# A change to a kernel

A Trainium2 kernel in raw Bass. Each change is traced through the code before it is run; then its result is given, and at the end why.

## The inputs

From the reference program:

~~~python
D_MODEL = 1024
BATCH = 1
SEQ = 256
DEPTH = 1
N_META = 16
RMS_EPS = 1e-6
N_HEADS = 16
HEAD_DIM = 64
ATTN_WIDTH = N_HEADS * HEAD_DIM
ROT_DIM = HEAD_DIM // 4
ROPE_THETA = 500000.0
IDX_HEADS = 8
IDX_DIM = 64
IDX_ROT_DIM = IDX_DIM // 4
TOPK_KEYS_MAX = 256
Q_BLOCK = 128
SSM_INNER = 2 * D_MODEL
SSM_HEAD_DIM = 64
SSM_HEADS = SSM_INNER // SSM_HEAD_DIM
SSM_GROUPS = 4
SSM_STATE = 128
CONV_WIDTH = 4
CONV_CH = SSM_INNER + 2 * SSM_GROUPS * SSM_STATE
CHUNK = 128
N_EXPERTS = 32
TOP_K = 4
EXPERT_FF = D_MODEL
SWIGLU_LIMIT = 7.0
SWIGLU_ALPHA = 1.702
N_BRANCH = 2
IN_SPLITS = (ATTN_WIDTH, ATTN_WIDTH, ATTN_WIDTH, IDX_HEADS * IDX_DIM, IDX_DIM, IDX_HEADS, SSM_INNER, SSM_INNER, SSM_GROUPS * SSM_STATE, SSM_GROUPS * SSM_STATE, SSM_HEADS, N_BRANCH * D_MODEL)
IN_WIDTH = sum(IN_SPLITS)
kernel_name = "hybrid_dsa_ssd_moe_block"
_drawn_inputs = setup_inputs
def setup_inputs(seed: int = 0) -> dict:
    key = jax.random.key(seed)
    ks = jax.random.split(key, 21)
    def nrm(k, shape, scale):
        return jax.random.normal(k, shape, jnp.float32) * scale
    dt0 = jnp.exp(jax.random.uniform(ks[6], (DEPTH, SSM_HEADS), jnp.float32) * (math.log(0.1) - math.log(0.001)) + math.log(0.001))
    return {
        'x': nrm(ks[0], (BATCH, SEQ, D_MODEL), 1.0),
        'meta_tokens': nrm(ks[1], (N_META, D_MODEL), 1.0),
        'norm1_g': 1.0 + nrm(ks[2], (DEPTH, D_MODEL), 0.05),
        'w_in': nrm(ks[3], (DEPTH, D_MODEL, IN_WIDTH), D_MODEL ** -0.5),
        'conv_w': nrm(ks[4], (DEPTH, CONV_WIDTH, CONV_CH), CONV_WIDTH ** -0.5),
        'conv_b': nrm(ks[5], (DEPTH, CONV_CH), 0.02),
        'dt_bias': dt0 + jnp.log(-jnp.expm1(-dt0)),
        'a_log': jnp.log(jax.random.uniform(ks[7], (DEPTH, SSM_HEADS), jnp.float32, 1.0, 16.0)),
        'd_skip': 1.0 + nrm(ks[8], (DEPTH, SSM_HEADS), 0.1),
        'ssm_norm_g': 1.0 + nrm(ks[9], (DEPTH, SSM_INNER), 0.05),
        'w_o_attn': nrm(ks[10], (DEPTH, ATTN_WIDTH, D_MODEL), ATTN_WIDTH ** -0.5),
        'w_o_ssm': nrm(ks[11], (DEPTH, SSM_INNER, D_MODEL), SSM_INNER ** -0.5),
        'w_out': nrm(ks[12], (DEPTH, D_MODEL, D_MODEL), D_MODEL ** -0.5),
        'norm2_g': 1.0 + nrm(ks[13], (DEPTH, D_MODEL), 0.05),
        'w_router': nrm(ks[14], (DEPTH, D_MODEL, N_EXPERTS), D_MODEL ** -0.5),
        'b_router': nrm(ks[15], (DEPTH, N_EXPERTS), 0.01),
        'w_gate_up': nrm(ks[16], (DEPTH, N_EXPERTS, D_MODEL, 2 * EXPERT_FF), D_MODEL ** -0.5),
        'b_gate_up': nrm(ks[17], (DEPTH, N_EXPERTS, 2 * EXPERT_FF), 0.02),
        'w_down': nrm(ks[18], (DEPTH, N_EXPERTS, EXPERT_FF, D_MODEL), EXPERT_FF ** -0.5),
        'b_down': nrm(ks[19], (DEPTH, N_EXPERTS, D_MODEL), 0.02),
        'final_g': 1.0 + nrm(ks[20], (D_MODEL,), 0.05),
    }
def setup_inputs(seed=0):
    import zlib
    import numpy as np
    out = dict(_drawn_inputs(seed))
    spreads = {}
    factors = {'b_gate_up': 5.693, 'b_down': 6.619}
    for name, (base, spread) in spreads.items():
        noise = np.random.default_rng([zlib.crc32(name.encode()), seed]).standard_normal(out[name].shape)
        drawn = base * np.exp(spread * noise) if base else spread * noise
        out[name] = jnp.asarray(drawn.astype(out[name].dtype))
    for name, factor in factors.items():
        out[name] = (out[name] * factor).astype(out[name].dtype)
    return out
~~~

## The kernel

This version passes the check below. Parts that the changes do not touch are left out, as marked.

~~~python
import math
import numpy as np
import concourse.bass as bass
from concourse import mybir
F32 = mybir.dt.float32
BF16 = mybir.dt.bfloat16
I32 = mybir.dt.int32
U32 = mybir.dt.uint32
ALU = mybir.AluOpType
ACT = mybir.ActivationFunctionType
AX = mybir.AxisListType
P = 128
D = 1024
# ... lines 14 to 16 left out
RT = SEQ // P
KD = D // P
HEADS, HD = 16, 64
# ... lines 20 to 27 left out
GH = SSM_HEADS // GROUPS
CONV_W = 4
CONV_TILES = (SSM_INNER + 2 * GROUPS * P) // P
EXPERTS = 32
TOP_K = 4
# ... lines 33 to 36 left out
SLOTS = 64
OVERFLOW_MAX = SEQ * TOP_K // SLOTS
MASKED = -3.0e38
PICKED = -3.3e38
UNROUTED = 1000.0
# ... lines 42 to 47 left out
BLOCKS = (["S"] + [f"X{i}" for i in range(6)] + [f"Z{i}" for i in range(4)] + ["QI", "K0", "K1", "V0", "V1", "Q0", "Q1"]
          + ["G2", "G3"] + [f"OS{i}" for i in range(4)] + ["G0", "G1", "OA0", "OA1", "WO0", "WO1"])
GATE_ORDER = (2, 3, 0, 1)
PAIRS = HEADS // 2
# ... lines 52 to 59 left out
def constants():
    part = np.arange(P)[:, None]
    free = np.arange(P)[None, :]
    inv = np.exp(np.float32(-math.log(ROPE_THETA)) * np.arange(HALF, dtype=np.float32) / np.float32(HALF)).astype(np.float32)
    ang = np.arange(T_ALL, dtype=np.float32)[:, None] * inv[None, :]
    table = np.concatenate([np.cos(ang), np.sin(ang)], axis=1).astype(np.float32)
    rope = np.zeros((P, 3, ROT), np.float32)
    rope[:, 0] = table[N_META:N_META + P]
    rope[:, 1] = table[N_META + P:]
    rope[:N_META, 2] = table[:N_META]
    block = np.arange(1, 4)[:, None]
    parts = {
# ... lines 72 to 78 stand in the diff
        "row_expert": part % EXPERTS,
        "rope": rope.reshape(P, -1),
        "codes": np.tile((EXPERTS * block + np.arange(EXPERTS)[None, :]).reshape(1, -1), (P, 1)),
        "thresholds": np.tile((SLOTS * block + 0 * np.arange(EXPERTS)[None, :]).reshape(1, -1), (P, 1)),
        "turns": np.tile(np.arange(OVERFLOW_MAX), (P, 1)),
# ... lines 84 to 88 left out
    return np.concatenate([a.astype(np.float32) for a in parts.values()], axis=1), where
def build(nc, x, x_t, cols_in, heads_in, w_small, w_blocks, w_router, b_router, w_gate_up, b_gate_up, w_down, b_down, final_g, out):
# ... lines 91 to 98 left out
    ident, tri_le, tri_lt, ones = cst("ident"), cst("tri_le"), cst("tri_lt"), mem("ones", P)[:, :]
    slots = cst("slots").rearrange("p (b s) -> p b s", b=4)
# ... lines 101 to 103 left out
    hrow = mem("hrow", RT * D)[:, :].rearrange("p (t d) -> p t d", t=RT)
# ... lines 105 to 126 left out
    def split(ap, a):
        return ap.rearrange("p (a b) -> p a b", a=a)
# ... lines 129 to 186 left out
    hn2 = split(carve(RT * D), RT)
# ... lines 188 to 192 left out
    logit, dense_w, routed, posm = (split(carve(2 * EXPERTS), 2) for _ in range(4))
    v8, idxf, e4, w4 = (split(carve(16), 2) for _ in range(4))
    idx8 = split(mem("idx8", 16, U32)[:, :], 2)
    pick = split(carve(2 * 4 * EXPERTS), 2)
    dwT = split(carve(2 * P), 2)
    rstat = carve(16)
# ... lines 199 to 204 left out
    xe_flat = hnT.rearrange("p k t -> p (k t)")[:, 0:512]
# ... lines 206 to 213 left out
    act, actT, xrow = upc, sig, y_sb
# ... lines 215 to 231 left out
    PS = nc.alloc_psum_tensor("ps", [P, 8, 512], F32)
    def bank(i):
        return PS[:, i, :]
# ... lines 235 to 276 left out
    sq2, rstd2, hn2_ok, hn2T_ps = sem("sq2"), sem("rstd2"), sem("hn2_ok"), sem("hn2T_ps")
    logit_ps, negv_ok, e4_ok, dense_ok, route_ps, route_ok = (sem(n) for n in (
        "logit_ps", "negv_ok", "e4_ok", "dense_ok", "route_ps", "route_ok"))
    routed_ok = sem("routed_ok")
    dwT_ok = sem("dwT_ok")
# ... lines 282 to 286 left out
    h2T_dve, h2T_act, wr_ok, count_ok = sem("h2T_dve"), sem("h2T_act"), sem("wr_ok"), sem("count_ok")
    hot_ok, bias_ps, xrow_ps2, xrow_sb, selw_ok = (sem(n) for n in ("hot_ok", "bias_ps", "xrow_ps2", "xrow_sb", "selw_ok"))
    sel_ok, selT_ps, selT_ok, xe_ps, xe_ok, gu_ps, gmin_ok, upc_ok, upg_ok, sig_ok, act_ok = (sem(n) for n in (
# ... lines 290 to 303 left out
    with block:
        @block.sync
        def _(sp):
# ... lines 307 to 329 left out
            for n, name in enumerate(BLOCKS):
# ... lines 331 to 339 left out
                if name == "WO0":
                    sp.wait_ge(pv_ps, PAIRS)
# ... lines 342 to 350 left out
                if name == "Q0":
                    sp.wait_ge(arg_ok, 3 * GROUPS)
                    sp.dma_start(hrow, x[0].rearrange("(t p) d -> p t d", p=P)).then_inc(hrow_in, 16)
# ... lines 354 to 365 left out
            def load_expert(u, e, peeled=False):
# ... lines 367 to 370 left out
                for kind, parts, load, freed, counts in (("gu", GU_PARTS, load_gate_up, gu_free, KD), ("dn", DN_PARTS, load_down, dn_free, 4)):
                    per = KD // parts
                    for i in range(parts):
# ... lines 374 to 381 left out
                        for n, part in enumerate(halves):
                            sp.wait_ge(freed, (u - ago) * counts + counts * (part[-1] + 1) // KD)
# ... lines 384 to 403 left out
            sp.wait_ge(hn2_ok, RT)
# ... lines 405 to 429 left out
        def _(pool):
# ... lines 431 to 433 left out
            for i in range(3):
# ... lines 435 to 437 left out
                pool.tensor_tensor(bias_raw, bias_raw, bias_part16, ALU.subtract).then_inc(bias_part, 1)
# ... lines 439 to 441 left out
            def add_squares(g):
                pool.wait_ge(ysq_ok, g + 1)
                pool.tensor_tensor(y_square[:, 0:512], y_square[:, 0:512], y_square[:, 512:1024], ALU.add).then_inc(ysq_sum, 1)
                pool.wait_ge(ysq_sum, 2 * g + 1)
                pool.tensor_tensor(y_square[:, 0:256], y_square[:, 0:256], y_square[:, 256:512], ALU.add).then_inc(ysq_sum, 1)
# ... lines 447 to 459 left out
        def _(pe):
            def turn(dst, src):
                return pe.transpose(dst, src, ident[0:src.shape[0], 0:src.shape[0]])
# ... lines 463 to 474 left out
            for j in range(CONV_TILES):
# ... lines 476 to 489 left out
                if j == 0:
                    pe.wait_ge(sums_ok, 4)
                    pe.matmul(bank(0)[:, 0:T_ALL], ones, squares[0][:, 0:T_ALL], start=True, stop=True).then_inc(sums_ps, 1)
# ... lines 493 to 512 left out
            def group_sums(g):
                pe.wait_ge(ysq_sum, 2 * g + 2)
                pe.wait_ge(xrow_ok, 3 * min(g + 2, GROUPS))
                pe.matmul(bank(4)[:, 0:SEQ], ones, y_square[:, 0:SEQ], start=True, stop=True).then_inc(gsum_ps, 1)
# ... lines 517 to 677 left out
            def filler(n):
                if n < 2:
                    pe.wait_ge(turn_ok, 3 + KD)
                    gate(n)
                elif n < 4:
                    pe.wait_ge(gate_ok, n - 1)
                    gate(n)
                elif n < 12:
                    if n < 6:
                        pe.wait_ge(gate_ok, n - 1)
                    elif 8 <= n < 10:
                        pe.wait_ge(os_ok, n - 7)
                    ssm_out(n - 4)
                else:
                    if n < 14:
                        pe.wait_ge(os_ok, n - 9)
                    else:
                        pe.wait_ge(gate_ok, n - 9)
                    gate(n - 8)
# ... lines 697 to 706 left out
            def turn_probs(p):
# ... lines 708 to 711 left out
                for o in range(2):
                    pe.wait_ge(prob_ok, 2 * p + o + 1)
                    pr = prob[:, (2 * p + o) % 4]
                    turn(bank(2 + o)[0:32, 384:512], pr[:, 0:32])
                    turn(bank(4 + p % 2)[0:32, 256 + P * o:384 + P * o], pr[:, 144:176])
                    for i, c in enumerate((16, 160, 288)):
                        mm = turn(bank(2 + o)[:, at(i)], pr[:, c:c + P])
# ... lines 719 to 729 left out
                mm.then_inc(pv_ps, 1)
            filler(0)
            pe.wait_ge(rope_ok, 6)
# ... lines 733 to 747 stand in the diff
                if t:
                    pe.wait_ge(gate_ok, 7 + c)
                for k in range(KD):
# ... lines 751 to 753 left out
            def turn_u(t):
                pe.wait_ge(u_ok, 2 * t + 2)
                for k in range(KD):
                    mm = turn(bank(2 * t + k // 4)[:, at(k % 4)], gates[:, t, P * k:P * k + P])
                mm.then_inc(uT_ps, 1)
            pe.wait_ge(attnT_ok, PAIRS)
# ... lines 760 to 773 left out
            def turn_rows(t, cs):
                pe.wait_ge(h2_ok, 2 * t + cs[-1] + 1)
                for c in cs:
                    for i in range(4):
                        k = 4 * c + i
                        mm = turn(bank(4 + 2 * t + c)[:, P * i:P * i + P], hrow[:, t, P * k:P * k + P])
# ... lines 780 to 790 left out
            def open_sum(t, c):
                return pe.matmul(bank(2 * t + c), ident, hrow[:, t, 512 * c:512 * c + 512], start=True, stop=False, skip_group_check=True)
# ... lines 793 to 805 left out
            open_sum(0, 0)
            router(1, 1)
            open_sum(0, 1)
# ... lines 809 to 821 stand in the diff
            def keep_warm(n, width=512):
                for i in range(n):
                    pe.matmul(bank(6)[:, 0:width], ident, cst("slots")[:, 0:width], start=True, stop=True)
            def down_bias(quarters):
                if quarters:
                    pe.wait_ge(bdn_in, 16)
                for n in quarters:
                    t, c = n // 2, n % 2
                    pe.matmul(bank(n), dwT[0:EXPERTS, t, :], bdn[0:EXPERTS, 512 * c:512 * c + 512],
                              start=False, stop=False, skip_group_check=True)
            quarters = [(b, a) for b in range(2) for a in range(2)]
            def gather(u):
                pe.wait_ge(hn2_ok, 2)
                pe.wait_ge(sel_ok, u + 1)
                for t in range(RT):
                    for c in range(2):
# ... lines 838 to 850 stand in the diff
                                   bias_parts[0:96, FF * b + 512 * a:FF * b + 512 * a + 512], start=True, stop=False)
                mm.then_inc(bias_ps, 1)
            def part_of(u, kind, i, peeled):
                if isinstance(u, int) and (u, kind, i) in held:
# ... lines 855 to 858 left out
                if isinstance(u, int) and u == FINE and part == (GU_PARTS if kind == "gu" else DN_PARTS) - 1 and 2 * (i % len(whole)) >= len(whole):
                    pe.wait_ge(late_half[kind], 16)
                    return None
                skipped = sum(whole <= set(parts) for e, parts in HELD.items() if not isinstance(u, int) or e < u) if peeled else 0
                more = 0 if isinstance(u, int) and u == 0 else 16 * 3 if kind == "dn" or part == 0 else 16
                pe.wait_ge((gu_in if kind == "gu" else dn_in)[part], (u - skipped) * 16 + 32 + more)
                return None
            def gate_up(u, peeled):
                for k in range(KD):
                    w = part_of(u, "gu", k, peeled)
                    w = w[0] if w else gu_chunk[k]
                    for b, a in quarters:
                        mm = pe.matmul(bank(4 + b)[64 * a:64 * a + 64, :], xe[:, 2 * (k % 4) + k // 4, :],
                                       w[:, FF * b + 512 * a:FF * b + 512 * a + 512], start=False, stop=(k == KD - 1))
                    mm.then_inc(gu_free, 1)
            def turn_selection(u):
                pe.wait_ge(selw_ok, u + 1)
                for t in range(RT):
                    mm = turn(bank(7)[:, P * t:P * t + P], selw[:, t, :])
                mm.then_inc(selT_ps, 1)
            def turn_act(u):
                pe.wait_ge(act_ok, u + 1)
                for j in range(4):
                    mm = turn(bank(4)[:, P * j:P * j + P], act[:, P * j:P * j + P])
                mm.then_inc(actT_ps, 1)
            def down(u, peeled):
                pe.wait_ge(actT_ok, u + 1)
                pe.wait_ge(selT_ok, u + 1)
                for kk in range(KD):
# ... lines 888 to 890 left out
                    for c in range(2):
                        mm = pe.matmul(bank(7)[64 * c:64 * c + 64, :], actT[:, P * j + SLOTS * a:P * j + SLOTS * a + SLOTS],
# ... lines 893 to 895 left out
            def scatter(done):
                pe.wait_ge(ysb_ok, done)
                for t in range(RT):
                    for c in range(2):
                        mm = pe.matmul(bank(2 * t + c), selT[64 * c:64 * c + 64, P * t:P * t + P], y_sb[64 * c:64 * c + 64, :],
                                       start=False, stop=False, skip_group_check=True)
                    mm.then_inc(scat_ps if t else scat_top_ps, 1)
            def prepare(u):
                gather(u)
                turn_tokens(u)
                start_bias(u)
            def unit(u, ahead, peeled=False, owed=True, biases=()):
# ... lines 908 to 914 left out
                else:
                    keep_warm(2)
                turn_act(u)
                if ahead:
                    turn_tokens(u + 1)
                else:
                    keep_warm(1, P)
                down(u, peeled)
# ... lines 923 to 936 stand in the diff
            unit(BIASED, True, biases=range(2))
            unit(BIASED + 1, True, biases=range(2, 4))
            with pe.Fori(BIASED + 2, LOOPED) as u:
# ... lines 940 to 950 left out
        def _(act_e):
            chain = [0]
            def link(ins):
                chain[0] += 1
                ins.then_inc(act_chain, 1)
                act_e.wait_ge(act_chain, chain[0])
            def act_f(o, i, f, **kw):
                return nc.scalar.activation(o, i, f, **kw)
            def copy(o, i):
                return nc.scalar.activation(o, i, ACT.Copy)
            act_e.wait_ge(zeroed, 3)
            act_f(stat[:, 9:10], stat[:, 8:9], ACT.Sqrt)
            for i in range(2):
                act_e.wait_ge(x_in[i], 16)
                act_f(squares[i], xT[:, 4 * i:4 * i + 4, :].rearrange("p k t -> p (k t)"), ACT.Square).then_inc(sq1, 1)
            act_e.wait_ge(sums_ps, 1)
            act_f(rstd_row, bank(0)[:, 0:T_ALL], ACT.Sqrt, scale=1.0 / D, bias=stat[:, 8:9]).then_inc(root1, 1)
# ... lines 968 to 971 left out
            link(act_f(dt_e, dt_n, ACT.Exp))
            act_e.wait_ge(vec_in, 16)
            act_f(ea_log, bc[:, 1, :], ACT.Exp)
            act_f(dt_l, dt_e, ACT.Ln, bias=ones[:, 0:1]).then_inc(dt_act, 1)
            for j in range(CONV_TILES):
                act_e.wait_ge(conv_ok, j + 1)
                act_f(xbcT[:, j, :], conv_acc[:, j % 3, :], ACT.Silu, bias=convb_col[j]).then_inc(xbc_ok, 1)
# ... lines 979 to 984 left out
                if j == 11:
                    act_e.wait_ge(acs_ps, 1)
                    copy(acs.rearrange("p a b -> p (a b)"), bank(0)[:, 0:128]).then_inc(dt_act, 1)
                    act_f(neg_acs.rearrange("p a b -> p (a b)"), bank(0)[:, 0:64], ACT.Copy, scale=-1.0)
# ... lines 989 to 991 left out
            def decay_exp(g, rows, first, last):
# ... lines 993 to 1008 left out
            def squared(g):
# ... lines 1010 to 1012 left out
                act_f(y_square, yT.rearrange("p j t -> p (j t)"), ACT.Square).then_inc(ysq_ok, 1)
            def rooted(g):
                act_e.wait_ge(gsum_ps, g + 1)
                act_e.wait_ge(*((ssmT_ok, 4 * g) if g else (sums_out, 16)))
                act_f(rstd_y, bank(4)[:, 0:SEQ], ACT.Sqrt, scale=1.0 / 512, bias=stat[:, 8:9]).then_inc(groot_ok, 1)
            for g in range(GROUPS):
# ... lines 1019 to 1031 left out
                for hf in range(2):
# ... lines 1033 to 1035 left out
                    act_f(gated[:, 512 * hf:512 * hf + 512], bank(6 + hf), ACT.Tanh, scale=0.5).then_inc(tanh_ok, 1)
# ... lines 1037 to 1046 left out
            def relu(n, banks, width):
# ... lines 1048 to 1050 left out
                act_f(split(relu_b[:, n % 2, 0:2 * width], 2), PS[:, banks:banks + 2, 0:width], ACT.Relu, scale=HD ** -0.5).then_inc(relu_ok, 1)
# ... lines 1052 to 1089 left out
            def gate_tanh(n):
                b, t = GATE_ORDER[n // 2], n % 2
                act_e.wait_ge(gate_ps, n + 1)
                act_f(gates[:, t, 512 * b:512 * b + 512], bank(6 + t), ACT.Tanh, scale=0.5).then_inc(gate_ok, 1)
            def filled(n):
                if n < 4:
                    gate_tanh(n)
                elif n >= 12:
                    gate_tanh(n - 8)
            def head_exp(h):
# ... lines 1100 to 1103 left out
                act_f(pr[:, 0:144], s[:, 0:144], ACT.Exp, scale=HD ** -0.5, bias=st[:, 2:3], accum_out=st[:, 4:5])
                act_f(pr[:, 144:416], s[:, 144:416], ACT.Exp, scale=HD ** -0.5, bias=st[:, 3:4], accum_out=st[:, 5:6]).then_inc(exp_s_ok, 1)
            def attn_copy(p):
                act_e.wait_ge(pv_ps, p + 1)
                copy(attnT[:, p, :], bank(4 + p % 2)[:, 0:SEQ]).then_inc(attnT_ok, 1)
            filled(0)
            queries_turned(2)
# ... lines 1111 to 1121 stand in the diff
                    act_e.wait_ge(pT_ps, 2 * p + o + 1)
                    if o:
# ... lines 1124 to 1130 stand in the diff
                copy(uT[:, 0:4, P * t:P * t + P], split(bank(2 * t), 4)).then_inc(uT_act, 1)
            def square(t, c):
                act_e.wait_ge(h2_ok, 2 * t + c + 1)
                act_f(junk[2 * t + c], hrow[:, t, 512 * c:512 * c + 512], ACT.Square, accum_out=rstat[:, 2 * t + c:2 * t + c + 1]).then_inc(sq2, 1)
# ... lines 1135 to 1137 left out
            act_f(stat[:, 10:11], stat[:, 8:9], ACT.Sqrt)
# ... lines 1139 to 1142 left out
            square(1, 1)
            rows_turned(1)
            act_e.wait_ge(rstd2, 1)
            act_f(rstat[:, 6:8], rstat[:, 6:8], ACT.Sqrt, scale=1.0 / D, bias=stat[:, 8:9]).then_inc(rstd2, 1)
# ... lines 1147 to 1157 stand in the diff
                copy(xrow, bank(6)).then_inc(xrow_sb, 1)
            def unit(u, ahead, last=False):
                act_e.wait_ge(selT_ps, u + 1)
                act_e.wait_ge(scat_ps, u + 1)
                copy(selT, bank(7)[:, 0:256]).then_inc(selT_ok, 1)
                act_e.wait_ge(gmin_ok, u + 1)
                act_f(sig, gmin, ACT.Sigmoid, scale=ALPHA).then_inc(sig_ok, 1)
                if ahead:
                    tokens_out(u + 1)
                act_e.wait_ge(actT_ps, u + 1)
                copy(actT, bank(4)).then_inc(actT_ok, 1)
                if not last:
# ... lines 1170 to 1176 stand in the diff
            for u in range(LOOPED, EXPERTS):
                unit(u, u < EXPERTS - 1, last=u == EXPERTS - 1)
            act_e.wait_ge(route_ok, 1)
            over = act_e.value_load(n_over[0:1, 0:1], min_val=0, max_val=OVERFLOW_MAX)
# ... lines 1181 to 1185 left out
            act_f(stat[:, 13:14], stat[:, 8:9], ACT.Sqrt)
            for t in range(RT):
                act_e.wait_ge(*((scat_ps, EXPERTS + 1) if t else (scat_top_ps, EXPERTS)))
                act_f(junk2[t], PS[:, 2 * t:2 * t + 2, :], ACT.Square, accum_out=rstat[:, t:t + 1]).then_inc(sq3, 1)
                act_e.wait_ge(sq3, t + 1)
                act_f(rstat[:, 2 + t:3 + t], rstat[:, t:t + 1], ACT.Sqrt, scale=1.0 / D, bias=stat[:, 8:9]).then_inc(root3, 1)
        @block.vector
        def _(dve):
            V = nc.vector
            chain = [0]
            def link(ins):
                chain[0] += 1
                ins.then_inc(dve_chain, 1)
                dve.wait_ge(dve_chain, chain[0])
            V.memset(small_t[:, 208:312], 0.0).then_inc(zeroed, 1)
            V.memset(stat[:, 8:9], EPS).then_inc(zeroed, 1)
            V.memset(ones, 1.0).then_inc(zeroed, 1)
# ... lines 1203 to 1208 left out
            for n in (4, 2, 1):
                other = squares[1][:, 0:4 * T_ALL] if n == 4 else squares[0][:, n * T_ALL:2 * n * T_ALL]
                V.tensor_tensor(squares[0][:, 0:n * T_ALL], squares[0][:, 0:n * T_ALL], other, ALU.add).then_inc(sums_ok, 2 if n == 1 else 1)
# ... lines 1212 to 1214 left out
            V.reciprocal(rstd_row, rstd_row).then_inc(rstd1, 1)
# ... lines 1216 to 1219 left out
            def conv(j):
# ... lines 1221 to 1224 left out
                if j < RAW:
                    link(V.tensor_tensor(unscaled[:, j, :], ps[:, 0:T_ALL], rstd_row, ALU.mult))
                    ps = unscaled[:, j, :]
                link(V.tensor_scalar(ca, ps[:, 0:T_ALL], conv_col[3][j], None, ALU.mult))
                for back in range(1, CONV_W):
                    i = V.scalar_tensor_tensor(out=ca[:, back:], in0=ps[:, 0:T_ALL - back], scalar=conv_col[3 - back][j],
                                               in1=ca[:, back:], op0=ALU.mult, op1=ALU.add)
                    if back < CONV_W - 1:
                        link(i)
                i.then_inc(conv_ok, 1)
            def decay_args(g, n):
                hs = slice(GH * g, GH * g + GH)
                rows, first, last, col = ((0, 0, 4, 0), (1, 0, GH, P), (0, 4, GH, 0))[n]
# ... lines 1238 to 1245 left out
            for j in range(CONV_TILES):
# ... lines 1247 to 1252 left out
                if j == RAW + 1:
                    dve.wait_ge(dt_act, 1)
                    V.scalar_tensor_tensor(out=dtv, in0=dt_x, scalar=0.0, in1=dt_l, op0=ALU.max, op1=ALU.add).then_inc(dt_dve, 1)
# ... lines 1256 to 1258 left out
                if j == 14:
                    dve.wait_ge(dt_act, 2)
                    V.tensor_tensor(to_end[0:32, :], acs[0:32, 3, :], acs[0:32, 2, :], ALU.subtract).then_inc(dt_dve, 1)
                if j in (21, 22, 23):
                    decay_args(0, j - 21)
            def decay_products(g):
                dve.wait_ge(cb_ps, g + 1)
                V.tensor_tensor(split(cb[:, 0:4 * P], 2)[:, :, 0:P], split(bank(3), 2)[:, :, 0:P],
                                tri_le.unsqueeze(1).broadcast_to([P, 2, P]), ALU.mult).then_inc(cb_masked, 1)
# ... lines 1268 to 1270 left out
                for n, (d, c, width) in enumerate(((decay0[:, 0:4, :], cb[:, 0:SEQ], SEQ), (decay1, cb[:, SEQ:SEQ + P], P),
                                                   (decay_meta, cb[:, 3 * P:3 * P + SEQ], SEQ), (decay0[:, 4:GH, :], cb[:, 0:SEQ], SEQ))):
                    dve.wait_ge(exp_ok, 4 * g + n + 1)
                    V.tensor_tensor(d, d, c.unsqueeze(1).broadcast_to([P, d.shape[1], width]), ALU.mult).then_inc(decay_ok, 1)
            def gate_z(g, hf):
                dve.wait_ge(tanh_ok, 2 * g + hf + 1)
                v = gated[:, 512 * hf:512 * hf + 512]
                V.scalar_tensor_tensor(out=v, in0=v, scalar=1.0, in1=bank(6 + hf), op0=ALU.add, op1=ALU.mult).then_inc(z_used, 1)
            def y_sum(g):
# ... lines 1280 to 1282 left out
                for j in range(4):
                    V.scalar_tensor_tensor(out=yT[:, j, :], in0=xbcT[:, 4 * g + j, N_META:T_ALL], scalar=skip_col[4 * g + j],
                                           in1=bank(j % 2)[:, SEQ * (j // 2):SEQ * (j // 2) + SEQ], op0=ALU.mult, op1=ALU.add).then_inc(y_read, 1)
# ... lines 1286 to 1307 left out
            def rope(v, tiles, n_heads, tab):
# ... lines 1309 to 1318 left out
                V.tensor_tensor(b, tmp[2], tmp[3], ALU.add).then_inc(rope_ok, 1)
# ... lines 1320 to 1328 left out
            def add_index_heads(n, t, heads_of):
                keys = P * (t + 1)
                dve.wait_ge(relu_ok, n + 1)
                for i in heads_of:
                    for o in range(2):
                        w = small[:, t, 64 + 2 * i + o:65 + 2 * i + o]
                        first = 512 * o + keys * (i - heads_of[0])
# ... lines 1336 to 1349 left out
            for t in range(RT):
# ... lines 1351 to 1353 left out
                link(V.tensor_tensor(work[:, t, keys - P:keys], score[:, t, keys - P:keys], cst("causal_neg"), ALU.add))
            for r in range(TOPK_KEYS // 8):
# ... lines 1356 to 1358 left out
                link(j)
# ... lines 1360 to 1362 left out
                link(j)
# ... lines 1364 to 1369 left out
            link(j)
            for t in range(RT):
                j = V.tensor_tensor(am[t][:, P * t:P * t + P], am[t][:, P * t:P * t + P], cst("causal"), ALU.mult)
            link(j)
            for t in range(RT):
                j = V.tensor_scalar(am[t], am[t], 1.0, 1.0e30, ALU.subtract, ALU.mult)
# ... lines 1376 to 1384 left out
            def head_scores(h):
# ... lines 1386 to 1389 left out
                link(V.tensor_tensor(s, bank(h % 2)[:, 0:416], amask, ALU.add))
                V.tensor_reduce(st[:, 0:1], s[:, 0:144], AX.X, ALU.max)
                link(V.tensor_reduce(st[:, 1:2], s[:, 144:416], AX.X, ALU.max))
                V.tensor_scalar(st[:, 2:4], st[:, 0:2], -(HD ** -0.5), None, ALU.mult).then_inc(s_ok, 1)
            def head_norm(h):
                dve.wait_ge(exp_s_ok, h + 1)
                st, pr = head_stat[:, h % 4], prob[:, h % 4]
                link(V.reciprocal(st[:, 6:8], st[:, 4:6]))
                V.tensor_scalar(pr[:, 0:144], pr[:, 0:144], st[:, 6:7], None, ALU.mult)
                V.tensor_scalar(pr[:, 144:416], pr[:, 144:416], st[:, 7:8], None, ALU.mult).then_inc(prob_ok, 1)
            def gated_ssm(t, c):
                dve.wait_ge(os_ps, 4 * c + t + 3)
                g = gates[:, t, D + 512 * c:D + 512 * c + 512]
                V.scalar_tensor_tensor(out=g, in0=g, scalar=1.0, in1=bank(6 + t), op0=ALU.add, op1=ALU.mult).then_inc(os_ok, 1)
            head_scores(0)
            head_scores(1)
            for p in range(PAIRS):
                head_norm(2 * p)
                head_norm(2 * p + 1)
# ... lines 1409 to 1417 stand in the diff
                for c in range(2):
                    g, s1 = (gates[:, t, at + 512 * c:at + 512 * c + 512] for at in (0, D))
                    dve.wait_ge(gate_ok, 8)
                    dve.wait_ge(oa_ps, 2 * t + c + 1)
                    link(V.scalar_tensor_tensor(out=g, in0=g, scalar=1.0, in1=bank(4 + 2 * t + c), op0=ALU.add, op1=ALU.mult))
                    dve.wait_ge(os_ok, 4)
                    V.tensor_tensor(g, g, s1, ALU.add).then_inc(u_ok, 1)
# ... lines 1425 to 1429 left out
            def residual(t, c):
                dve.wait_ge(hrow_in, 16)
                dve.wait_ge(wo_ps, 2 * t + c + 1)
                h = hrow[:, t, 512 * c:512 * c + 512]
                V.scalar_tensor_tensor(out=h, in0=bank(2 * t + c), scalar=0.5, in1=h, op0=ALU.mult, op1=ALU.add).then_inc(h2_ok, 1)
# ... lines 1435 to 1438 left out
            V.tensor_tensor(w_r, w_r, g2_cols.unsqueeze(2).broadcast_to([P, KD, EXPERTS]), ALU.mult).then_inc(wr_ok, 1)
# ... lines 1440 to 1446 left out
            V.tensor_tensor(rstat[:, 6:8], rstat[:, 0:4:2], rstat[:, 1:4:2], ALU.add).then_inc(rstd2, 1)
            dve.wait_ge(rstd2, 2)
            V.reciprocal(rstat[:, 6:8], rstat[:, 6:8]).then_inc(rstd2, 1)
            dve.wait_ge(rstd2, 3)
            dve.wait_ge(logit_ps, 2)
            for t in range(RT):
                j = V.scalar_tensor_tensor(out=logit[:, t, :], in0=bank(4 + 2 * t)[:, 0:EXPERTS], scalar=rstat[:, 6 + t:7 + t],
                                           in1=br_bc, op0=ALU.mult, op1=ALU.add)
            link(j)
# ... lines 1456 to 1462 stand in the diff
            link(V.tensor_copy(idxf, idx8))
            pick4 = pick.rearrange("p t (i e) -> p t i e", i=TOP_K)
# ... lines 1465 to 1480 stand in the diff
                for t in range(RT):
                    j = V.tensor_scalar(sel[:, t, :], slot_ids(b)[:, 0:SLOTS], posm[:, t, bass.ds(e, 1)], None, ALU.is_equal)
# ... lines 1483 to 1491 stand in the diff
                for t in range(RT):
                    j = V.tensor_scalar(selw[:, t, :], slot_ids(b), posm[:, t, bass.ds(e, 1)], dense_w[:, t, bass.ds(e, 1)],
                                        ALU.is_equal, ALU.mult)
# ... lines 1495 to 1503 left out
                V.scalar_tensor_tensor(out=upc, in0=upc, scalar=1.0, in1=gmin, op0=ALU.add, op1=ALU.mult).then_inc(upg_ok, 1)
                dve.wait_ge(upg_ok, u + 1)
                dve.wait_ge(sig_ok, u + 1)
                V.tensor_tensor(act, upc, sig, ALU.mult).then_inc(act_ok, 1)
# ... lines 1508 to 1522 stand in the diff
                unit(u, u, None, u < EXPERTS - 1)
            dve.wait_ge(dn_free, EXPERTS * 4)
            V.tensor_copy(y_sb, bank(7)).then_inc(ysb_ok, 1)
            over = dve.value_load(n_over[0:1, 0:1], min_val=0, max_val=OVERFLOW_MAX)
            with dve.If(over > 0):
                link(V.tensor_tensor_scan(seq[0:1, :], ones[0:1, 0:96], flags[0:1, :], 0.0, ALU.mult, ALU.add))
                link(V.tensor_tensor(seq[0:1, :], seq[0:1, :], flags[0:1, :], ALU.mult))
                link(V.tensor_scalar(seq[0:1, :], seq[0:1, :], 1.0, None, ALU.subtract))
                link(V.tensor_tensor(one_hot[0:1], seq[0:1, :].unsqueeze(1).broadcast_to([1, OVERFLOW_MAX, 96]),
                                     cst("turns")[0:1, :].unsqueeze(2).broadcast_to([1, OVERFLOW_MAX, 96]), ALU.is_equal))
                link(V.tensor_tensor(one_hot[0:1], one_hot[0:1], cst("codes")[0:1, :].unsqueeze(1).broadcast_to([1, OVERFLOW_MAX, 96]), ALU.mult))
                link(V.tensor_reduce(codes_f[0:1, :], one_hot[0:1], AX.X, ALU.add))
                V.tensor_copy(codes[0:1, :], codes_f[0:1, :]).then_inc(codes_ok, 1)
                dve.wait_ge(codes_ok, 1)
                with dve.Fori(0, over) as j:
# ... lines 1538 to 1540 left out
                    tokens_in(jj + EXPERTS)
# ... lines 1542 to 1544 left out
            for t in range(RT):
                dve.wait_ge(root3, t + 1)
                V.reciprocal(rstat[:, 4 + t:5 + t], rstat[:, 2 + t:3 + t]).then_inc(rstd3, 1)
                dve.wait_ge(rstd3, t + 1)
                V.scalar_tensor_tensor(out=split(final[:, t, :], 2), in0=PS[:, 2 * t:2 * t + 2, :], scalar=rstat[:, 4 + t:5 + t],
                                       in1=split(gf_bc, 2), op0=ALU.mult, op1=ALU.mult).then_inc(out_ok, 1)
_INS = ["x", "x_t", "cols_in", "heads_in", "w_small", "w_blocks", "w_router", "b_router", "w_gate_up", "b_gate_up", "w_down", "b_down", "final_g"]
def laid_out(inputs):
    w_in = np.asarray(inputs["w_in"])[0].reshape(KD, P, -1)
    o_ssm, o_attn, w_out = (np.asarray(inputs[n])[0] for n in ("w_o_ssm", "w_o_attn", "w_out"))
    def block(name):
        i = int(name[-1]) if name[-1].isdigit() else 0
        if name[:2] == "OS":
            return o_ssm[D * (i % 2):D * (i % 2) + D].reshape(KD, P, -1)[:, :, 512 * (i // 2):512 * (i // 2) + 512]
        if name[:2] in ("OA", "WO"):
            return (o_attn if name[:2] == "OA" else w_out).reshape(KD, P, -1)[:, :, 512 * i:512 * i + 512]
        base = {"X": C_X, "Z": C_Z, "K": C_K, "V": C_V, "Q": C_Q, "G": C_GATE}[name[0]]
        at = C_QI if name == "QI" else base + 512 * i
        return w_in[:, :, at:at + 512]
    def rows(a):
        return a.transpose(1, 0, 2).reshape(P, -1)
    gate_up = np.asarray(inputs["w_gate_up"])[0].reshape(EXPERTS, GU_PARTS, KD // GU_PARTS, P, 2 * FF)
    down = np.asarray(inputs["w_down"])[0].reshape(EXPERTS, DN_PARTS, KD // DN_PARTS, P, D)
    seq = np.concatenate([np.asarray(inputs["meta_tokens"]), np.asarray(inputs["x"])[0]], axis=0)
    columns = [np.asarray(inputs[n])[0].reshape(-1, P).T for n in ("conv_w", "conv_b", "norm1_g", "ssm_norm_g", "norm2_g")]
    columns.append(np.repeat(np.asarray(inputs["d_skip"])[0], HD).reshape(-1, P).T)
    heads = np.concatenate([np.asarray(inputs[n])[0] for n in ("dt_bias", "a_log")])
    blocks = [rows(block(name)) for name in BLOCKS[1:]]
    blocks[0] = blocks[0].reshape(P, KD, 4, P).transpose(0, 2, 1, 3).reshape(P, SLOT)
    return {
        **inputs,
        "x_t": seq.T.reshape(2, 4, P, T_ALL).transpose(0, 2, 1, 3).reshape(2, P, 4 * T_ALL),
        "cols_in": np.concatenate(columns, axis=1),
        "heads_in": np.broadcast_to(heads, (P, 64)),
        "w_small": rows(np.concatenate([w_in[:, :, C_KI:C_KI + 72], w_in[:, :, C_DT:C_DT + 32]], axis=2)),
# ... lines 1580 to 1598 left out
~~~

## The check

Each version is built for the chip and then run in the instruction-level simulator with its race detector on. The run must end, and the outputs must be finite and agree with the reference within bounds. A version can fail by a data race, a semaphore race, a deadlock, NaN or inf, wrong values, a read of memory that it has not written, or a refusal by the build. The simulator fills memory that was never written with NaN and refuses most reads of bytes that still belong to an earlier tile.

## Change 1, to the kernel above

~~~diff
--- before.py
+++ after.py
@@ -72,7 +72,7 @@
         "ident": (part == free),
         "tri_le": (part <= free),
         "tri_lt": (part < free),
-        "slots": np.tile((SLOTS * np.arange(4)[:, None] + free % SLOTS).reshape(1, -1), (P, 1)),
+        "slots": np.tile((UNROUTED + SLOTS * np.arange(4)[:, None] + free % SLOTS).reshape(1, -1), (P, 1)),
         "causal": (free <= part),
         "causal_neg": np.where(free <= part, 0.0, MASKED),
         "experts": np.tile(np.arange(EXPERTS), (P, 1)),
@@ -733,15 +733,16 @@
             turn_queries(4)
             turn_queries(6)
             scores(0)
+            filler(1)
             for p in range(PAIRS):
                 if p + 1 < PAIRS:
                     scores(p + 1)
-                filler(p + 1)
+                filler(p + 2)
                 if p:
                     values(p - 1)
                 turn_probs(p)
             values(PAIRS - 1)
-            for n in range(PAIRS + 1, 2 * PAIRS):
+            for n in range(PAIRS + 2, 2 * PAIRS):
                 filler(n)
             def attn_out(t, c):
                 loaded(pe, f"OA{c}")
@@ -809,13 +810,11 @@
             open_sum(1, 0)
             open_sum(1, 1).then_inc(scat_ps, 1)
             pe.wait_ge(routed_ok, 1)
-            pe.matmul(bank(6)[:, 0:32], tri_lt, routed[:, 0, :], start=True, stop=True)
-            pe.matmul(bank(6)[:, 32:64], ones, routed[:, 0, :], start=True, stop=False)
-            pe.matmul(bank(6)[:, 32:64], tri_lt, routed[:, 1, :], start=False, stop=True).then_inc(route_ps, 1)
-            def counts():
-                for t in range(RT):
-                    pe.matmul(bank(4)[:, 0:32], ones, routed[:, t, :], start=(t == 0), stop=(t == 1))
+            pe.matmul(bank(7)[:, 0:64], tri_lt, routed.rearrange("p t e -> p (t e)"), start=True, stop=True)
+            pe.matmul(bank(7)[:, 32:64], ones, routed[:, 0, :], start=False, stop=True, skip_group_check=True).then_inc(route_ps, 1)
+            def turn_weights():
                 pe.wait_ge(dense_ok, 1)
+                pe.wait_ge(count_ok, 1)
                 for t in range(RT):
                     mm = turn(bank(7)[0:EXPERTS, P * t:P * t + P], dense_w[:, t, :])
                 mm.then_inc(route_ps, 1)
@@ -838,13 +837,14 @@
                         mm = pe.matmul(bank(6)[64 * c:64 * c + 64, :], sel[:, t, :], hn2[:, t, 512 * c:512 * c + 512],
                                        start=(t == 0), stop=(t == RT - 1))
                 mm.then_inc(xrow_ps2, 1)
-            def turn_tokens(u):
+            def turn_tokens(u, into=5):
                 pe.wait_ge(xrow_sb, u + 1)
                 for j in range(4):
-                    mm = turn(bank(5)[:, P * j:P * j + P], xrow[:, P * j:P * j + P])
+                    mm = turn(bank(into)[:, P * j:P * j + P], xrow[:, P * j:P * j + P])
                 mm.then_inc(xe_ps, 1)
-            def start_bias(u):
-                pe.wait_ge(xe_ok, u + 1)
+            def start_bias(u, first=False):
+                if not first:
+                    pe.wait_ge(xe_ok, u + 1)
                 pe.wait_ge(hot_ok, u + 1)
                 for b, a in quarters:
                     mm = pe.matmul(bank(4 + b)[64 * a:64 * a + 64, :], one_expert[0:96, :],
@@ -923,14 +923,14 @@
                 if ahead:
                     start_bias(u + 1)
             gather(0)
-            counts()
-            turn_tokens(0)
-            pe.wait_ge(xrow_sb, 1)
-            keep_warm(1)
             pe.wait_ge(bias_part, 6)
+            pe.matmul(bank(4)[:, 0:EXPERTS], ones, routed[:, 0, :], start=True, stop=False)
+            pe.matmul(bank(4)[:, 0:EXPERTS], ones, routed[:, 1, :], start=False, stop=True).then_inc(route_ps, 1)
+            turn_tokens(0, into=6)
             pe.wait_ge(count_ok, 1)
-            start_bias(0)
-            pe.wait_ge(dwT_ok, 1)
+            start_bias(0, first=True)
+            turn_weights()
+            pe.wait_ge(xe_ok, 1)
             unit(0, True, owed=False)
             with pe.Fori(1, BIASED) as u:
                 unit(u, True)
@@ -1111,11 +1111,12 @@
             queries_turned(3)
             head_exp(0)
             head_exp(1)
+            filled(1)
             for p in range(PAIRS):
                 if p + 1 < PAIRS:
                     head_exp(2 * p + 2)
                     head_exp(2 * p + 3)
-                filled(p + 1)
+                filled(p + 2)
                 if p:
                     attn_copy(p - 1)
                 for o in range(2):
@@ -1124,7 +1125,7 @@
                         copy(probT[0:N_META, :, 512:640], split(bank(4 + p % 2)[0:N_META, 256:512], 2))
                     copy(probT[:, o, 0:512], bank(2 + o)).then_inc(pT_ok, 1)
             attn_copy(PAIRS - 1)
-            for n in range(PAIRS + 1, 2 * PAIRS):
+            for n in range(PAIRS + 2, 2 * PAIRS):
                 filled(n)
             for t in range(RT):
                 act_e.wait_ge(uT_ps, t + 1)
@@ -1147,11 +1148,11 @@
             act_f(stat[:, 11:12], stat[:, 8:9], ACT.Exp)
             act_e.wait_ge(rstd2, 3)
             act_f(hn2[:, 0, :], hrow[:, 0, :], ACT.Copy, scale=rstat[:, 6:7]).then_inc(hn2_ok, 1)
+            act_f(hn2[:, 1, :], hrow[:, 1, :], ACT.Copy, scale=rstat[:, 7:8]).then_inc(hn2_ok, 1)
             act_e.wait_ge(negv_ok, 1)
             for t in range(RT):
                 i = act_f(e4[:, t, 0:4], v8[:, t, 0:4], ACT.Exp, bias=rstat[:, 8 + t:9 + t], accum_out=rstat[:, 10 + t:11 + t])
             i.then_inc(e4_ok, 1)
-            act_f(hn2[:, 1, :], hrow[:, 1, :], ACT.Copy, scale=rstat[:, 7:8]).then_inc(hn2_ok, 1)
             act_f(stat[:, 12:13], stat[:, 8:9], ACT.Sigmoid)
             def tokens_out(u):
                 act_e.wait_ge(xrow_ps2, u + 1)
@@ -1170,7 +1171,7 @@
                     act_e.wait_ge(dn_free, u * 4 + 4)
                     copy(y_sb, bank(7)).then_inc(ysb_ok, 1)
             tokens_out(0)
-            act_e.wait_ge(route_ps, 2)
+            act_e.wait_ge(route_ps, 3)
             copy(dwT[0:EXPERTS].rearrange("p a b -> p (a b)"), bank(7)[0:EXPERTS, 0:256]).then_inc(dwT_ok, 1)
             with act_e.Fori(0, LOOPED) as u:
                 unit(u, True)
@@ -1409,9 +1410,9 @@
                 if p + 1 < PAIRS:
                     head_scores(2 * p + 2)
                     head_scores(2 * p + 3)
-                if 5 <= p < 7:
+                if 4 <= p < 6:
                     dve.wait_ge(gate_ok, 4)
-                    gated_ssm(p - 5, 0)
+                    gated_ssm(p - 4, 0)
             gated_ssm(0, 1)
             gated_ssm(1, 1)
             for t in range(RT):
@@ -1456,7 +1457,6 @@
             for t in range(RT):
                 j = V.max(v8[:, t, :], logit[:, t, :])
             link(j)
-            V.tensor_scalar(rstat[:, 8:10], v8[:, :, 0:1].rearrange("p a b -> p (a b)"), -1.0, None, ALU.mult).then_inc(negv_ok, 1)
             for t in range(RT):
                 j = V.max_index(idx8[:, t, :], v8[:, t, :], logit[:, t, :])
             link(j)
@@ -1465,16 +1465,10 @@
             link(V.tensor_tensor(pick4, cst("experts").unsqueeze(1).unsqueeze(1).broadcast_to([P, 2, TOP_K, EXPERTS]),
                                  idxf[:, :, 0:TOP_K].unsqueeze(3).broadcast_to([P, 2, TOP_K, EXPERTS]), ALU.is_equal))
             V.tensor_reduce(routed, pick.rearrange("p t (i e) -> p t e i", i=TOP_K), AX.X, ALU.add).then_inc(routed_ok, 1)
-            dve.wait_ge(e4_ok, 1)
-            link(V.reciprocal(rstat[:, 10:12], rstat[:, 10:12]))
-            link(V.tensor_tensor(w4[:, :, 0:4], e4[:, :, 0:4], rstat[:, 10:12].unsqueeze(2).broadcast_to([P, 2, 4]), ALU.mult))
+            V.tensor_scalar(rstat[:, 8:10], v8[:, :, 0:1].rearrange("p a b -> p (a b)"), -1.0, None, ALU.mult).then_inc(negv_ok, 1)
             dve.wait_ge(routed_ok, 1)
-            link(V.tensor_tensor(pick4, pick4, w4[:, :, 0:TOP_K].unsqueeze(3).broadcast_to([P, 2, TOP_K, EXPERTS]), ALU.mult))
-            V.tensor_reduce(dense_w, pick.rearrange("p t (i e) -> p t e i", i=TOP_K), AX.X, ALU.add).then_inc(dense_ok, 1)
             dve.wait_ge(route_ps, 1)
-            dve.wait_ge(dense_ok, 1)
-            link(V.scalar_tensor_tensor(out=posm, in0=split(bank(6)[:, 0:64], 2), scalar=UNROUTED, in1=routed, op0=ALU.add, op1=ALU.mult))
-            link(V.tensor_scalar(posm, posm, UNROUTED, None, ALU.subtract))
+            link(V.scalar_tensor_tensor(out=posm, in0=split(bank(7)[:, 0:64], 2), scalar=UNROUTED, in1=routed, op0=ALU.add, op1=ALU.mult))
             def slot_ids(b):
                 return slots[:, 0, :] if b is None else slots[:, bass.ds(b, 1), :].rearrange("p b s -> p (b s)")
             def select(u, e, b):
@@ -1483,9 +1477,9 @@
                 j.then_inc(sel_ok, 1)
                 V.tensor_scalar(one_expert[0:96, :], cst("row_expert")[0:96, :].broadcast_to([96, SLOTS]),
                                 cst("experts")[0:96, bass.ds(e, 1)], None, ALU.is_equal).then_inc(hot_ok, 1)
-            def tokens_in(u):
+            def tokens_in(u, of=5):
                 dve.wait_ge(xe_ps, u + 1)
-                V.tensor_tensor(xe_flat.rearrange("p (j a s) -> p j a s", j=4, a=2), bank(5).rearrange("p (j a s) -> p j a s", j=4, a=2),
+                V.tensor_tensor(xe_flat.rearrange("p (j a s) -> p j a s", j=4, a=2), bank(of).rearrange("p (j a s) -> p j a s", j=4, a=2),
                                 g2_cols.rearrange("p (a j) -> p j a", a=2).unsqueeze(3).broadcast_to([P, 4, 2, SLOTS]),
                                 ALU.mult).then_inc(xe_ok, 1)
             def unit(u, e, b, ahead):
@@ -1508,15 +1502,21 @@
                 if ahead:
                     tokens_in(u + 1)
             select(0, 0, None)
+            dve.wait_ge(e4_ok, 1)
+            link(V.reciprocal(rstat[:, 10:12], rstat[:, 10:12]))
+            link(V.tensor_tensor(w4[:, :, 0:4], e4[:, :, 0:4], rstat[:, 10:12].unsqueeze(2).broadcast_to([P, 2, 4]), ALU.mult))
+            link(V.tensor_tensor(pick4, pick4, w4[:, :, 0:TOP_K].unsqueeze(3).broadcast_to([P, 2, TOP_K, EXPERTS]), ALU.mult))
+            V.tensor_reduce(dense_w, pick.rearrange("p t (i e) -> p t e i", i=TOP_K), AX.X, ALU.add).then_inc(dense_ok, 1)
             dve.wait_ge(route_ps, 2)
             V.tensor_copy(count[0:1, :], bank(4)[0:1, 0:32]).then_inc(count_ok, 1)
-            tokens_in(0)
+            tokens_in(0, of=6)
             dve.wait_ge(count_ok, 1)
             link(V.tensor_tensor(split(flags[0:1, :], 3), count[0:1, :].unsqueeze(1).broadcast_to([1, 3, EXPERTS]),
                                  split(cst("thresholds")[0:1, :], 3), ALU.is_gt))
             link(V.tensor_reduce(n_over_f[0:1, :], flags[0:1, :], AX.X, ALU.add))
             V.tensor_copy(n_over[0:1, :], n_over_f[0:1, :]).then_inc(route_ok, 1)
             dve.wait_ge(route_ok, 1)
+            dve.wait_ge(dense_ok, 1)
             with dve.Fori(0, LOOPED) as u:
                 unit(u, u, None, True)
             for u in range(LOOPED, EXPERTS):
~~~

### Trace

Step 1. Hunks in order.
- `slots` gains +UNROUTED (1000).
- PE attention: `filler(1)` is hoisted, the loop runs `filler(p + 2)`, and the tail starts at PAIRS + 2.
- PE routing: prefix sums move from bank 6 to bank 7 as two matmuls, and `counts()` becomes `turn_weights()` (bank 7, waits `dense_ok` and `count_ok`).
- `turn_tokens` gains `into`, and `start_bias` gains `first`.
- PE start-up: counts go to bank 4 with a `route_ps` increment, tokens 0 go to bank 6, the bias matmuls follow, then `turn_weights`, then a wait on `xe_ok`. The waits on `dwT_ok` and the second `xrow_sb` go, with `keep_warm(1)`.
- ACT: `filled` shifts by one, hn2[:, 1] moves before `negv_ok`, and the `route_ps` wait becomes 3.
- DVE: `gated_ssm` runs at p = 4, 5; `negv_ok` moves later; dense weights move after `select(0)`; posm loses its subtraction; tokens 0 are read from bank 6; a `dense_ok` wait stands before the loop.

Step 2. Do the slot comparisons still match? Routed entries are (pos + 1000) * 1; with pos = 5, posm = 1005 and slot 5 of block 0 is 1005. Block 3, slot 63 is 1255. An unrouted entry is 0 and equals no slot. All are integers exact in fp32. Both `is_equal` users read the same posm and slots. `keep_warm` only multiplies them into scratch bank 6. The values agree.

Step 3. Do the fillers cover 0 to 15 once, in one order on both engines? PE: 0, 1, then 2 to 9 for p = 0 to 7, then 10 to 15. ACT has the same list. `filler(2)` at p = 0 waits `gate_ok` 1, raised by `filled(0)`. `filler(3)` at p = 1 needs 2, given by `filled(1)`, which now stands before the ACT loop.

`gated_ssm(0, 0)` waits `os_ps` 3, reached by fillers 4, 5, 6. Filler 6 is now at p = 4, and the DVE asks at p = 4 after `head_scores(10)` and `head_scores(11)`, whose `scores(5)` precedes filler 6 on PE. `gated_ssm(1, 0)` needs `os_ps` 4, from filler 7 at p = 5. Fillers 8 and 9 (p = 6, 7) need `os_ok` 1 and 2, given at p = 4 and 5. `turn_probs(4)` needs `prob_ok` 10, from norms 8 and 9, which precede the DVE's `os_ps` wait. No cycle appears here. The banks of `turn_queries` and the bodies of `gate` and `loaded` are left out.

Step 4. Are the prefix sums right? The first matmul writes bank 7 columns 0:64 with start=True: tri_lt @ routed for both row tiles. The second adds ones @ routed[0] to columns 32:64 with start=False. The Trainium skill's PSUM page says that a matmul without `first_mm` accumulates where the written bit is set, and the first matmul set those bits. Columns 32:64 therefore hold the former sum. `routed` is one contiguous carve, so (t e) merges. The rows once turned into bank 7 (t = 1, c = 1) fed `router(1, 1)`, earlier on PE; that copy's waits are partly left out.

Step 5. Is posm read before bank 7 is overwritten? posm is linked before `select`, and the dense reduction that raises `dense_ok` comes later. `turn_weights` waits `dense_ok` 1, which closes the prefix-sum reader.

Step 6. Does the start-up handshake end? DVE: `sel_ok` 1, then `e4_ok` (ACT needs `negv_ok`, issued before posm), `dense_ok`, then the `route_ps` 2 wait. PE: `gather(0)` needs `hn2_ok` 2 and `sel_ok` 1; then the counts raise `route_ps` to 2; `turn_tokens(0, into=6)` needs `xrow_sb` 1 from ACT's `tokens_out(0)`. `count_ok` 1 comes from the DVE, then the bias, then `turn_weights` raises `route_ps` to 3, then `xe_ok` 1. ACT passes 3 and copies dwT. No cycle.

Step 7. Banks 4, 5 and 6 in that stretch. Count is in bank 4, and `start_bias` overwrites it after `wait_ge(count_ok, 1)`. Tokens 0 go to bank 6 after ACT's copy (`xrow_sb`), and the DVE reads bank 6 before `xe_ok` 1. The next PE write of bank 6 is `gather(1)`, behind the PE's `xe_ok` 1 wait. Bank 5 no longer holds tokens 0, so skipping `xe_ok` in the first bias is sound; `hot_ok` is still awaited.

Step 8. The dense-weight inputs: pick4 is overwritten after `routed_ok` 1 has been awaited, so the reduction that reads pick is complete. hn2[:, 1] needs rstat[:, 7], final at `rstd2` 3, which ACT awaited. What SP loads after `hn2_ok` RT is left out.

Step 9. The removed `pe.wait_ge(dwT_ok, 1)`: what did it hold? ACT runs `copy(dwT[0:EXPERTS]..., bank(7)[0:EXPERTS, 0:256]).then_inc(dwT_ok, 1)` after `route_ps` 3. The next PE writer of bank 7 is `turn_selection(0)`: `turn(bank(7)[:, P * t:P * t + P], selw[:, t, :])`, covering the same 32 partitions and 256 columns. Its own wait is `selw_ok` 1.

Does `selw_ok` imply ACT's copy? The DVE's selw for unit 0 follows `tokens_in(0)`, `route_ok` 1 and `dense_ok` 1. ACT's last contributions there are `e4_ok` and `xrow_sb`, both before the dwT copy in ACT's stream. `xe_ok` 1 on PE carries no more. `route_ps` 3 is raised by PE itself and only starts the copy.

Could a later ACT signal be awaited before `turn_selection(0)`? ACT's next instruction after dwT is `unit(0)`, which begins by waiting `selT_ps` 1, the very increment of `turn_selection(0)`. ACT can signal nothing in between except `dwT_ok`. No printed PE or DVE line waits on it any longer. The start of the PE unit is left out, and only an own `dwT_ok` wait there would help.

Step 10. Is dwT itself safe for `down_bias`? Units BIASED onward come after a `down` that waited `selT_ok`, which follows the dwT copy on ACT, a strict FIFO engine. That operand is ordered; the bank is not.

Step 11. Weighing. Arithmetic, counts and handshakes hold. The fault met first is bank 7 in unit 0: ACT's read for dwT against PE's transpose of selw, same bank and quadrant, with nothing printed ordering them. The PSUM page names a TensorE write meeting a ScalarE read there as a collision. In time, the copy may finish before selw is ready, which leaves some chance of a pass if the detector looks at actual overlap or if an unseen wait exists. The forecast is a data race.

Verdict before the run: it fails with a data race (chance of passing: 30 in 100).

### Result

The version failed with a data race.

~~~text
PsumBankConflict: PSUM bank conflict (core 0): PE WRITE(ps) and the earlier Activation READ(ps) both use PSUM bank 7, partitions 0-31, and nothing orders them: the earlier instruction is Activation instruction #276 and engine PE is only synchronized with Activation instructions through #275.
Prior Instruction I-4312 : ACT Activation wait:S[route_ps]>=3 out=[dt.float32@arena_set+10080:[[16800, 32], [1, 256]]] in=[dt.float32@ps_set+3584:[[4096, 32], [1, 256]], 0, 1, 0] func=ActivationFunctionType.Copy  update:S[dwT_ok]++1
Current Instruction I-1965 :  PE Matmult wait:S[selw_ok]>=1 out=[dt.float32@ps_set+3584:[[4096, 128], [1, 128]]] in=[dt.float32@const_set:[[1441, 128], [1, 128]], dt.float32@ssmT_set+128:[[4096, 128], [1, 128]]] start_tensor_calc=True stop_tensor_calc=True is_transpose=True tile_size=(128, 128) tile_position=(0, 0) 
~~~

## Trying a fix

Step 9 found this fault. Activation #276, `copy(dwT...)` behind `route_ps` 3, reads bank 7; the transpose of `turn_selection(0)`, behind `selw_ok` 1, overwrites it while PE knows Activation only through #275. The repair gives PE that copy's `dwT_ok` increment before unit 0.

~~~diff
--- before.py
+++ after.py
@@ -932,4 +932,5 @@
             turn_weights()
             pe.wait_ge(xe_ok, 1)
+            pe.wait_ge(dwT_ok, 1)
             unit(0, True, owed=False)
             with pe.Fori(1, BIASED) as u:
~~~

The wait stands after `turn_weights()`, so PE has issued the third `route_ps` increment before it asks for the copy; ACT needs nothing later from PE, and no cycle forms. Every bank 7 write of unit 0 then follows the read. What remains is a second fault behind the first, in left-out lines: what SP loads after `hn2_ok`, or a bank still read when the earlier fillers reach it. The attention part ran before the reported conflict, which makes a pass likely. Chance of passing: 88 in 100.

The patched version passed the check.

The pass confirms that the `dwT_ok` wait orders the pair and that the forecast's left-out risks raise nothing in this check; the patched version was not run on a chip. The patch cures the fault by restoring one deleted line, placed after the `xe_ok` wait. It gives up any overlap of the copy with PE work of unit 0 ahead of its transposes. The head of `turn_selection(u)`, for unit 0, is a narrower place.

## Why change 1 failed

The deciding rule is the PSUM page's: accesses by two engines to one bank and 32-partition quadrant must be ordered. Before the change, the PE wait on `dwT_ok` ahead of `unit(0, ...)` gave that order. Later units have it through ACT's `selT_ok`, which follows the copy.

A chip is exposed too: by the PSUM page an overlap raises `PSUM_COLLISION` and can spoil the read, here of the turned expert weights. Whether the two overlap in time on a chip was not tested.

The trace in hindsight. The forecast was right, and step 9 decided it: it looked for a signal raised after the copy that reaches the next writer of the bank, and found none.

Step 9 rested partly on the left-out start of the PE `unit`; the message settles that no wait there orders the pair. Step 3 relied on left-out bodies, and step 4 on partly left-out waits of the copy that reads the turned rows. The patched version leaves both as the change made them and passes this check. Step 10's ordering of the dwT operand holds.

To carry over. When a start-up sequence is rearranged and a wait on a copy's completion is deleted, find the next writer, on another engine, of the bank and quadrant that the copy reads, and the readers of what the copy writes. Check that a signal raised by the copy itself, or ordered after it, reaches each of them first; a semaphore that only starts the copy does not count.
